# A change to a kernel

A Trainium2 kernel in Tile for eight cores. Each change is traced through the code before it is run; then its result is given, and at the end why.

## The inputs

From the reference program:

~~~python
D_MODEL = 1024
BATCH = 1
SEQ = 512
DEPTH = 2
N_MIXERS = 2
N_MLSTM_LAYERS = (DEPTH + 1) // 2
N_CONV_LAYERS = DEPTH // 2
M_HEADS = 4
M_DV = D_MODEL // M_HEADS
M_DQK = M_DV // 2
M_QK_WIDTH = 2 * M_HEADS * M_DQK
M_V_WIDTH = M_HEADS * M_DV
M_IN_WIDTH = M_QK_WIDTH + M_V_WIDTH + M_V_WIDTH + 2 * M_HEADS
M_CONV_K = 4
M_CHUNK = 64
FGATE_BIAS = 3.0
C_KERNEL = 31
D_FF = 2816
F_CONV_K = 3
EPS = 1e-6
kernel_name = "hybrid_mlstm_conformer_convffn"
_first_inputs = setup_float32
_narrow_inputs = setup_float32
~~~

The reference program's inputs, by name, type and shape, before any split over the cores:

~~~text
x: bfloat16 [1, 512, 1024]
norm_mix: bfloat16 [2, 1024]
norm_ffn: bfloat16 [2, 1024]
norm_final: bfloat16 [1024]
m_w_in: bfloat16 [1, 1024, 3080]
m_conv_w: bfloat16 [1, 4, 1024]
m_conv_b: bfloat16 [1, 1024]
m_b_gates: bfloat16 [1, 8]
m_head_norm: bfloat16 [1, 1024]
m_w_out: bfloat16 [1, 1024, 1024]
c_w_in: bfloat16 [1, 1024, 2048]
c_b_in: bfloat16 [1, 2048]
c_dw_w: bfloat16 [1, 31, 1024]
c_dw_b: bfloat16 [1, 1024]
c_ln_g: bfloat16 [1, 1024]
c_ln_b: bfloat16 [1, 1024]
c_w_out: bfloat16 [1, 1024, 1024]
c_b_out: bfloat16 [1, 1024]
f_w_up: bfloat16 [2, 1024, 5632]
f_conv_w: bfloat16 [2, 3, 5632]
f_conv_b: bfloat16 [2, 5632]
f_w_down: bfloat16 [2, 2816, 1024]
~~~

## The kernel

This version passes the check below. Parts that the changes do not touch are left out, as marked.

~~~python
import math
from concourse import bass, mybir
BF = mybir.dt.bfloat16
F32 = mybir.dt.float32
I16 = mybir.dt.int16
A = mybir.AluOpType
ACT = mybir.ActivationFunctionType
AX = mybir.AxisListType
ALL = ("core_a", "core_b", "hbm")
EPS = 1e-6
D = 1024
KP = (118, 117, 117)
NBANK = 7
NPE = 21
def input_shard_spec():
    return {
        "norm_ffn": (None, ALL),
        "norm_final": (ALL,),
        "m_head_norm": (None, ALL),
        "m_w_out": (None, None, ALL),
        "c_dw_w": (None, None, ALL),
        "c_dw_b": (None, ALL),
# ... lines 23 to 25 left out
        "c_b_out": (None, ALL),
        "f_w_down": (None, None, ALL),
    }
class Lazy:
    def __init__(self, vt, shadow, chain):
        self.vt, self.shadow, self.chain = vt, shadow, chain
    def _with(self, name, *a, **k):
        f = getattr(self.shadow, name)
        return Lazy(self.vt, f(*a, **k), self.chain + [(name, a, k)])
    def __getitem__(self, key):
        return self._with("__getitem__", key)
    def rearrange(self, *a, **k):
        return self._with("rearrange", *a, **k)
    @property
    def shape(self):
        return self.shadow.shape
    @property
    def dtype(self):
        return self.shadow.dtype
    def resolve(self, banks):
        ap = banks[self.vt.bank]
        for name, a, k in self.chain:
            ap = getattr(ap, name)(*a, **k)
        return ap
class VTile:
    def __init__(self):
        self.bank, self.left, self.free_at = None, 0, 0.0
class Op:
    def __init__(self, eng, cost, emits):
        self.eng, self.cost, self.emits = eng, cost, emits
        self.deps, self.succ, self.vts = {}, [], set()
        self.lat, self.bias, self.start, self.end = 0.0, 0.0, None, None
        self.prio = 0.0
        self.send = 0
class Sched:
    XE = 0.17
    def __init__(self, nc, banks, shadow):
        self.nc, self.banks, self.shadow = nc, banks, shadow
        self.ops, self.hist = [], {}
        self.bias = 0.0
        self.grp = None
    def psum(self):
        vt = VTile()
        return Lazy(vt, self.shadow, [])
    def _span(self, ap):
        if isinstance(ap, Lazy):
            return ("ps", id(ap.vt)), 0, 1 << 30
        t = ap.tensor
        isz = 4 if ap.dtype == F32 else 2
        tsz = 4 if t.dtype == F32 else 2
        fs = tsz
        for n in t.shape[1:]:
            fs *= n
        off = ap.offset
        if not isinstance(off, int):
            return t.name, 0, 1 << 30
        lo = (off * isz) % fs
        ext = sum(abs(st) * (n - 1) for st, n in list(ap.ap)[1:])
        return t.name, lo, lo + (ext + 1) * isz
    def _touch(self, op, ap, write):
        if isinstance(ap, Lazy):
            op.vts.add(ap.vt)
        key, lo, hi = self._span(ap)
        h = self.hist.setdefault(key, [])
        for l, r, o, w in h:
            if (w or write) and l < hi and lo < r and o is not op:
                op.deps[o] = True
        if write:
            h[:] = [e for e in h if not (lo <= e[0] and e[1] <= hi and e[2] is not op)]
        h.append((lo, hi, op, write))
    def rec(self, eng, cost, fn, reads, writes):
        op = Op(eng, cost, [fn])
        op.bias = self.bias
        for r in reads:
            self._touch(op, r, False)
        for w in writes:
            self._touch(op, w, True)
        self.ops.append(op)
        return op
    @staticmethod
    def _isap(x):
        return isinstance(x, Lazy) or (hasattr(x, "tensor") and hasattr(x, "ap"))
    def call(self, eng, obj, method, a, k):
        reads, writes = [], []
        for i, x in enumerate(a):
            if self._isap(x):
                (writes if i == 0 else reads).append(x)
        for n, x in k.items():
            if self._isap(x):
                (writes if n in ("out", "accum_out") else reads).append(x)
        cost = self.cost(eng, method, a, k, reads, writes)
        banks = self.banks
        def res(x):
            return x.resolve(banks) if isinstance(x, Lazy) else x
        def fn():
            getattr(obj, method)(*[res(x) for x in a], **{n: res(x) for n, x in k.items()})
        if method == "matmul":
            o = writes[0]
            last = self.grp
            if last and self.ops and self.ops[-1] is last and last.wkey is o.vt and len(last.emits) < 4:
                last.emits.append(fn)
                last.cost += cost
                for r in reads:
                    self._touch(last, r, False)
                last.deps.pop(last, None)
                return last
            op = self.rec(eng, cost, fn, reads, writes)
            op.wkey = o.vt
            self.grp = op
            return op
        return self.rec(eng, cost, fn, reads, writes)
    def cost(self, eng, method, a, k, reads, writes):
        n = 1
        big = max(reads + writes, key=lambda x: self._n(x))
        n = self._n(writes[0])
        if eng == "PE":
            rhs = k["rhs"]
            if rhs.dtype == F32:
                return max(4 * rhs.shape[-1], 450) / 1.95e3
            return max(rhs.shape[-1], 26) / 1.95e3
        if eng == "DVE":
            n = self._n(big) if method in ("tensor_reduce",) else n
            ps = any(isinstance(x, Lazy) for x in reads)
            f32 = any(x.dtype == F32 and self._n(x) > 4 for x in reads)
            if method == "tensor_tensor_scan":
                return 0.06 + 2 * n / 960
            if method == "scalar_tensor_tensor":
                return 0.07 + n / 960 + (0.06 if self._isap(k.get("scalar")) else 0)
            if method == "tensor_tensor":
                return 0.07 + n / 960 * (1 if ps or f32 else 0.5)
            if method == "tensor_reduce":
                return 0.09
            m = 1 if ps else 0.5
            return 0.065 + n / 960 * m + (0.06 if n > 16 and self._isap(k.get("scalar1")) else 0)
        if eng == "ACT":
            c = 0.08 + n / 1400 + (0 if any(isinstance(x, Lazy) for x in reads) else 0.045)
            c += 0.093 * (self._isap(k.get("scale")) + self._isap(k.get("bias")))
            return c + (0.09 if "accum_out" in k else 0)
        if method == "tensor_tensor" and k.get("op") == A.pow:
            return 0.34 + 0.16 * n
        return 0.1 + n * 0.0024
    @staticmethod
    def _n(x):
        n = 1
        for d in x.shape[1:]:
            n *= d
        return n
    def loaded(self, ap, t):
        op = self.rec("LOAD", 0.0, lambda: None, [], [ap])
        op.lat = t
        op.deps.clear()
        return op
    def run(self, dummy):
        ops = self.ops
        for o in ops:
            for d in o.deps:
                d.succ.append(o)
            for vt in o.vts:
                vt.left += 1
        for o in reversed(ops):
            o.prio = o.cost + o.lat + max([s.prio + (self.XE if s.eng != o.eng else 0) for s in o.succ], default=o.bias)
        need = {o: len(o.deps) for o in ops}
        early = {o: 0.0 for o in ops}
        free = {e: 0.0 for e in ("PE", "DVE", "ACT", "Pool", "LOAD", "DMA")}
        free.update(Pool=0.8, ACT=1.6)
        cand = {e: [] for e in free}
        for o in ops:
            if not need[o]:
                cand[o.eng].append(o)
        bank_free = [0.0] * NBANK
        order, left = [], len(ops)
        def bank_time(o):
            t = 0.0
            new = [vt for vt in o.vts if vt.bank is None]
            if new:
                avail = sorted(b for b in bank_free if b is not None)
                if len(avail) < len(new):
                    return None
                t = avail[len(new) - 1]
            return t
        while left:
            best = None
            for e, lst in cand.items():
                pick = None
                t0 = None
                for o in lst:
                    bt = bank_time(o)
                    if bt is None:
                        continue
                    st = max(free[e], early[o], bt)
                    t0 = st if t0 is None else min(t0, st)
                if t0 is None:
                    continue
                for o in lst:
                    bt = bank_time(o)
                    if bt is None:
                        continue
                    st = max(free[e], early[o], bt)
                    if st <= t0 + 0.04 and (pick is None or o.prio > pick[1].prio):
                        pick = (st, o)
                if best is None or pick[0] < best[0]:
                    best = pick
            assert best is not None, "no bank left"
            st, o = best
            cand[o.eng].remove(o)
            for vt in sorted([vt for vt in o.vts if vt.bank is None], key=id):
                b = min((x, i) for i, x in enumerate(bank_free) if x is not None)[1]
                vt.bank = b
                bank_free[b] = None
            o.start = st
            o.end = st + o.cost
            if o.eng != "LOAD":
                free[o.eng] = o.end
            fin = o.end + o.lat
            if o.send:
                d0 = max(o.end + 0.5, free["DMA"])
                free["DMA"] = d0 + o.send / 360e3 + 0.02
                fin = free["DMA"] + 0.5
            for vt in o.vts:
                vt.left -= 1
                if not vt.left:
                    bank_free[vt.bank] = fin + 0.1
            for s in o.succ:
                early[s] = max(early[s], fin + (self.XE if s.eng != o.eng else 0.0))
                need[s] -= 1
                if not need[s]:
                    cand[s.eng].append(s)
            order.append(o)
            left -= 1
        order.sort(key=lambda o: o.start)
        self.order = order
        pe = 1.6
        for o in order:
            if o.eng == "PE":
                gap = o.start - pe
                if pe == 1.6:
                    gap *= 0.6
                if gap > 0.4:
                    for _ in range(int((gap - 0.25) / 0.135)):
                        dummy()
                pe = o.end
            for fn in o.emits:
                fn()
class Eng:
    def __init__(self, sch, name, obj):
        self._s, self._n, self._o = sch, name, obj
    def __getattr__(self, method):
        return lambda *a, **k: self._s.call(self._n, self._o, method, a, k)
def kernel(tc, ins, outs):
    nc = tc.nc
# ... lines 276 to 278 left out
    ):
        banks = [pm.tile([128, 512], F32, name=f"bank{i}") for i in range(NBANK)]
        dum = pm.tile([128, 512], F32, name="dum")
        sch = Sched(nc, [b[:] for b in banks], banks[0][:])
        v, s, g, pe = (Eng(sch, n, o) for n, o in (("DVE", nc.vector), ("ACT", nc.scalar), ("Pool", nc.gpsimd), ("PE", nc.tensor)))
        mm = pe.matmul
        psum = sch.psum
        tiles = {}
        def T(name, shape, dt=F32):
            if name not in tiles:
                tiles[name] = cp.tile(shape, dt, name=name)
            return tiles[name]
        agP = [T(f"agP{h}", [128, 8, 256], BF) for h in range(2)]
# ... lines 292 to 298 left out
        dn = [T(f"dn{l}", [118, 8, 3, 128], BF) for l in range(2)]
        FR = [T(f"FR{l}", [4, 2, 352], BF) for l in range(2)]
        FT = [T(f"FT{l}", [118, 2, 3, 4]) for l in range(2)]
# ... lines 302 to 304 left out
        U = T("U", [128, 542], BF)
# ... lines 306 to 308 left out
        PA = T("PA", [8, 128], BF)
        PB = T("PB", [5, 2, 128], BF)
        PO = T("PO", [4, 128], BF)
        PD = T("PD", [31, 128], BF)
        PC = T("PC", [6, 128], BF)
        bg = T("bg", [128, 8], BF)
        gfin = T("gfin", [128, 128], BF)
# ... lines 316 to 329 left out
        V = T("V", [128, 4, 256], BF)
        kT = T("kT", [128, 512], BF)
        SE = T("SE", [128, 4, 512], BF)
        outq = []
        with tc.collective(replica_groups=[list(range(8))], shared_outs=[b[:] for b in bufs], sems=28) as cc:
            semi = iter(cc.sems)
            def allgather(dst, src, raw=False):
                sem = next(semi)
                def fn():
                    d, r = (dst.bitcast(I16), src.bitcast(I16)) if raw else (dst, src)
                    inc = cc.remote_dma_broadcast_einops(d, r, remote_sem=sem, repeat="R p f -> S p R f")
                    cc.wait_inc(sem, inc, acquire=[dst])
                op = sch.rec("Pool", 0.1, fn, [src], [dst])
                n = 1
                for q in src.shape:
                    n *= q
                op.send = 8 * n * (4 if src.dtype == F32 else 2)
                op.lat = 1.0 + op.send / 360e3
            ET = mybir.EngineType
# ... lines 349 to 358 left out
            nc.vector.tensor_copy(identb[:], identf[:])
            pid = nc.sync.partition_id()
            pida = nc.scalar.partition_id()
            pidv = nc.vector.partition_id()
            pidg = nc.gpsimd.partition_id()
            def load(q, ap, src, t):
                q.dma_start(out=ap, in_=src)
                sch.loaded(ap, t)
            win = ins["m_w_in"][0].rearrange("(k p) c -> p k c", p=128)
            load(nc.scalar, PA[:], ins["norm_mix"][0].rearrange("(k p) -> k p", p=128), 3.5)
            load(nc.scalar, bg[:], ins["m_b_gates"][0:1, :].to_broadcast([128, 8]), 4.5)
            for a in range(4):
                load(nc.sync, x[:, a, :], ins["x"][0, a * 128:(a + 1) * 128, :], 2.9 + 0.77 * a)
            load(nc.sync, wv[:, :, 256:264], win[:, :, 3072:3080], 6.0)
            load(nc.sync, wv[:, :, 0:256], win[:, :, bass.ds((pid // 2) * 256 + 1024, 256)], 7.3)
            hd = (pidg // 2) * 128
            load(nc.gpsimd, PD[:], ins["c_dw_w"][0], 6.0)
            load(nc.gpsimd, PB[0:4], ins["m_conv_w"][0].rearrange("t (u c) -> t u c", u=2)[:, :, bass.ds(hd, 128)], 6.0)
            load(nc.gpsimd, PB[4:5], ins["m_conv_b"][0:1].rearrange("t (u c) -> t u c", u=2)[:, :, bass.ds(hd, 128)], 7.0)
            load(nc.gpsimd, PO[0:1], ins["m_head_norm"][:, :], 7.0)
            load(nc.gpsimd, PO[1:3], ins["norm_ffn"][:, :], 8.0)
            load(nc.gpsimd, PO[3:4], ins["norm_mix"][1:2, bass.ds(pidg * 128, 128)], 8.0)
            nc.gpsimd.affine_select(out=triu[:], in_=triu[:], pattern=[[1, 128]], compare_op=A.is_ge, fill=0.0, base=0, channel_multiplier=-1)
            nc.gpsimd.affine_select(out=maskb[:], in_=maskb[:], pattern=[[1, 128]], compare_op=A.is_ge, fill=1e30, base=0, channel_multiplier=-1)
            load(nc.sync, wq[:, :, 0, :], win[:, :, bass.ds((pid // 2) * 128, 128)], 8.8)
            load(nc.sync, wq[:, :, 1, :], win[:, :, bass.ds((pid // 2) * 128 + 512, 128)], 10.2)
            load(nc.sync, wq[:, :, 2, :], win[:, :, bass.ds(pid * 128 + 2048, 128)], 11.7)
            load(nc.sync, xo[:], ins["x"][0].rearrange("(a p) d -> p a d", p=128)[:, :, bass.ds(pid * 128, 128)], 12.5)
            load(nc.sync, wout[:], ins["m_w_out"][0].rearrange("(k p) c -> p k c", p=128), 14.0)
            def load_ffn(l, t):
                load(nc.sync, FR[l][0:3], ins["f_conv_w"][l].rearrange("t (u c) -> t u c", u=2)[:, :, bass.ds(pid * 352, 352)], t)
                load(nc.sync, FR[l][3:4], ins["f_conv_b"][l:l + 1].rearrange("t (u c) -> t u c", u=2)[:, :, bass.ds(pid * 352, 352)], t)
                wu = ins["f_w_up"][l].rearrange("(k p) (u c) -> p k u c", p=128, u=2)
                for u in range(2):
                    load(nc.sync, up[l][:, :, u, :], wu[:, :, u, bass.ds(pid * 352, 352)], t + 2.2 * u + 2.2)
                wd = ins["f_w_down"][l].rearrange("(r c) d -> c r d", r=8)
                load(nc.sync, dn[l][0:117], wd[0:351].rearrange("(p j) r d -> p r j d", j=3), t + 6.8)
                load(nc.sync, dn[l][117:118, :, 0, :], wd[351:352], t + 6.8)
            load_ffn(0, 15.0)
            load(nc.sync, PC[0:2], ins["c_b_in"][:, :].rearrange("o (u c) -> (o u) c", u=2)[:, bass.ds(pid * 128, 128)], 23.0)
            for i, n in enumerate(("c_dw_b", "c_ln_g", "c_ln_b", "c_b_out")):
                load(nc.sync, PC[2 + i:3 + i], ins[n][:, :], 24.0)
            ci = ins["c_w_in"][0].rearrange("(k p) (u c) -> p k u c", p=128, u=2)
            for u in range(2):
                load(nc.sync, cin[:, :, u, :], ci[:, :, u, bass.ds(pid * 128, 128)], 26.0)
            load(nc.sync, cout[:], ins["c_w_out"][0].rearrange("(k p) c -> p k c", p=128), 27.0)
            load_ffn(1, 28.0)
            load(nc.sync, gfin[:], ins["norm_final"][:].rearrange("(o d) -> o d", o=1).to_broadcast([128, 128]), 36.0)
            def tcols(dst, src, n):
                p = psum()
                mm(p[:, 0:n], lhsT=src, rhs=identb[0:n, 0:n], start=True, stop=True)
                v.tensor_copy(out=dst, in_=p[0:dst.shape[0], 0:n])
            def bcast(col, n):
                p = psum()
                idt = identf if col.dtype == F32 else identb
                for a in range(n):
                    mm(p[:, a * 128:(a + 1) * 128], lhsT=col[:, a:a + 1].to_broadcast([128, 128]), rhs=idt[:], start=True, stop=True)
                return p
            def powmh(out, in_, n):
                g.tensor_tensor(out=out, in0=in_, in1=ndh[:, 0:n], op=A.pow)
# ... lines 419 to 421 left out
            for a in range(4):
                junk = SE[:, 2 * (a % 2):2 * (a % 2) + 2, :].rearrange("p a t -> p (a t)")
                s.activation(out=junk, in_=x[:, a, :], func=ACT.Square, scale=1.0 / 32, accum_out=ssq[:, a:a + 1])
                for kk in range(2):
                    p = psum()
                    for k in range(4):
                        mm(p[:, k * 128:(k + 1) * 128], lhsT=x[:, a, (kk * 4 + k) * 128:(kk * 4 + k + 1) * 128], rhs=identb[:], start=True, stop=True)
                    if not (kk == 1 and a >= 2):
                        v.tensor_tensor(
                            out=hT[:, kk * 4:kk * 4 + 4, 3 + a * 128:3 + (a + 1) * 128],
                            in0=p.rearrange("p (k t) -> p k t", k=4),
                            in1=pa[:, kk * 4:kk * 4 + 4, None].to_broadcast([128, 4, 128]),
                            op=A.mult,
                        )
# ... lines 436 to 454 left out
            GR = T("GR", [128, 4, 8])
# ... lines 456 to 489 left out
            def blocks(h):
                return [(a, max(0, a * 128 - h * 256)) for a in range(2 * h + 2)]
            def expo(h):
                for a, lo in blocks(h):
                    t0 = h * 256 + lo
                    if t0 == a * 128:
                        s.activation(out=E[:, a, t0:t0 + 128], in_=Mm[:, a, :], func=ACT.Exp, scale=-1.0, bias=Al[:, a:a + 1])
                        t0 += 128
                    if t0 < h * 256 + 256:
                        s.activation(out=E[:, a, t0:h * 256 + 256], in_=M[:, t0:h * 256 + 256], func=ACT.Exp, scale=-1.0, bias=Al[:, a:a + 1])
            def qko(h):
                sl = slice(h * 256, h * 256 + 256)
                for i in range(2):
                    p = psum()
                    for k in range(8):
                        mm(p[:, 0:259], lhsT=wq[:, k, i, :], rhs=hT[:, k, h * 256:h * 256 + 259], start=k == 0, stop=k == 7)
                    acc, qs, th = T(f"acc{i}", [128, 256]), T(f"qs{i}", [128, 259]), T(f"th{i}", [128, 256])
                    v.tensor_tensor(out=qs[:], in0=p[:, 0:259], in1=rb0[:, h * 256:h * 256 + 259], op=A.mult)
                    o = i * 5
                    s.activation(out=acc[:], in_=qs[:, 3:259], func=ACT.Identity, scale=pbt[:, o + 3:o + 4], bias=pbt[:, o + 4:o + 5])
                    for t in range(3):
                        v.scalar_tensor_tensor(out=acc[:], in0=qs[:, t:t + 256], scalar=pbt[:, o + t:o + t + 1], in1=acc[:], op0=A.mult, op1=A.add)
                    s.activation(out=th[:], in_=acc[:], func=ACT.Tanh)
                    dst = T(f"q{h}", [128, 256], BF)[:] if i == 0 else kT[:, sl]
                    v.scalar_tensor_tensor(out=dst, in0=th[:], scalar=1.0, in1=acc[:], op0=A.add, op1=A.mult)
                po = psum()
                for k in range(8):
                    mm(po[:, 0:256], lhsT=wq[:, k, 2, :], rhs=hT[:, k, 3 + h * 256:3 + h * 256 + 256], start=k == 0, stop=k == 7)
                os, tho = T("os", [128, 256]), T(f"tho{h}", [128, 256])
                v.tensor_tensor(out=os[:], in0=po[:, 0:256], in1=rb0[:, 3 + h * 256:259 + h * 256], op=A.mult)
                s.activation(out=tho[:], in_=os[:], func=ACT.Tanh, scale=0.5)
            def attn(h):
                q, tho = T(f"q{h}", None), T(f"tho{h}", None)
                bl = blocks(h)
                for a, lo in bl:
                    p = psum()
                    mm(p[:, lo:256], lhsT=kT[:, a * 128:(a + 1) * 128], rhs=q[:, lo:256], start=True, stop=True)
                    v.tensor_tensor(out=SE[:, a, h * 256 + lo:h * 256 + 256], in0=p[:, lo:256], in1=E[:, a, h * 256 + lo:h * 256 + 256], op=A.mult)
                nums, sq = [], []
                for o in range(2):
                    p = psum()
                    for n, (a, lo) in enumerate(bl):
                        mm(p[:, lo:256], lhsT=V[:, a, o * 128:(o + 1) * 128], rhs=SE[:, a, h * 256 + lo:h * 256 + 256], start=n == 0, stop=n == len(bl) - 1, skip_group_check=True)
                    nums.append(p)
                    t = T(f"sq{o}{h}", [128, 256], BF)
                    s.activation(out=t[:], in_=p[:, 0:256], func=ACT.Square)
                    sq.append(t)
                pd = psum()
                for a2 in range(2):
                    a = 2 * h + a2
                    for b in range(a + 1):
                        mm(pd[:, a2:a2 + 1], lhsT=SE[:, b, a * 128:(a + 1) * 128], rhs=onesb[:], start=b == 0, stop=b == a)
                for a2 in range(2):
                    for o in range(2):
                        mm(pd[:, 2 + a2:3 + a2], lhsT=sq[o][:, a2 * 128:(a2 + 1) * 128], rhs=onesb[:], start=o == 0, stop=o == 1)
                dc, mx, rs = T(f"dc{h}", [128, 4]), T(f"mx{h}", [128, 2]), T(f"rs{h}", [128, 2], BF)
                v.tensor_copy(out=dc[:], in_=pd[:, 0:4])
                v.tensor_tensor(out=mx[:], in0=dc[:, 0:2], in1=dc[:, 0:2], op=A.mult)
                v.tensor_tensor(out=mx[:], in0=mx[:], in1=em[:, 2 * h:2 * h + 2], op=A.max)
                v.scalar_tensor_tensor(out=mx[:], in0=mx[:], scalar=256 * EPS, in1=dc[:, 2:4], op0=A.mult, op1=A.add)
                powmh(rs[:], mx[:], 2)
                G, P = T(f"Y{h}", [128, 256]), T(f"P{h}", [128, 256], BF)
                v.scalar_tensor_tensor(out=G[:], in0=tho[:], scalar=1.0, in1=nums[0][:, 0:256], op0=A.add, op1=A.mult)
                pr = bcast(rs, 2)
                v.scalar_tensor_tensor(out=P[:], in0=G[:], scalar=hn8[:, 0:1], in1=pr[:, 0:256], op0=A.mult, op1=A.mult)
                allgather(agP[h][:], P[:])
            def send_x(h, gcol):
                sl = slice(h * 256, h * 256 + 256)
                xg, sq = T(f"xg{h}", [128, 260], BF), T(f"sqx{h}", [128, 256], BF)
                s.activation(out=sq[:], in_=xr[:, sl], func=ACT.Square)
                v.tensor_scalar(out=xg[:, 0:256], in0=xr[:, sl], scalar1=gcol, scalar2=None, op0=A.mult)
                p = psum()
                for a in range(2):
                    mm(p[:, a:a + 1], lhsT=sq[:, a * 128:(a + 1) * 128], rhs=onesb[:], start=True, stop=True)
                v.tensor_copy(out=xg[:, 256:260].bitcast(F32), in_=p[:, 0:2])
                allgather(agX[h][:, :, 2:262], xg[:], raw=True)
            def norm_x(i, h):
                B = agX[h]
                rb = rscale(h)
                if h == 0:
                    v.tensor_copy(out=B[:, :, 0:2], in_=zer[:, 0:16].rearrange("p (k t) -> p k t", k=8))
                else:
                    v.tensor_copy(out=B[:, :, 0:2], in_=halo[i // 2][:])
                for c in range(2):
                    v.tensor_tensor(out=B[:, c * 4:c * 4 + 4, 2:258], in0=B[:, c * 4:c * 4 + 4, 2:258], in1=rb[:, None, :].to_broadcast([128, 4, 256]), op=A.mult)
                if h == 0:
                    v.tensor_copy(out=halo[i // 2][:], in_=B[:, :, 256:258])
            def outproj(h):
                sl = slice(h * 256, h * 256 + 256)
                p = psum()
                for a2 in range(2):
                    a = 2 * h + a2
                    mm(p[:, a2 * 128:(a2 + 1) * 128], lhsT=xo[:, a, :], rhs=identb[:], start=a2 == 0, stop=False, skip_group_check=True)
                for k in range(8):
                    mm(p[:, 0:256], lhsT=wout[:, k, :], rhs=agP[h][:, k, :], start=False, stop=k == 7, skip_group_check=True)
                v.tensor_copy(out=xr[:, sl], in_=p[:, 0:256])
            def ffn_params(l):
                pp = psum()
                for u in range(2):
                    for j in range(3):
                        c = (u * 3 + j) * 4
                        mm(pp[0:KP[j], c:c + 4], lhsT=FR[l][:, u, j::3], rhs=identb[0:4, 0:4], start=True, stop=True)
                v.tensor_scalar(out=FT[l][0:117, 0], in0=pp[0:117, 0:12].rearrange("p (j t) -> p j t", j=3), scalar1=0.5, scalar2=None, op0=A.mult)
                v.tensor_copy(out=FT[l][0:117, 1], in_=pp[0:117, 12:24].rearrange("p (j t) -> p j t", j=3))
                v.tensor_scalar(out=FT[l][96:118, 0, 0], in0=pp[96:118, 0:4], scalar1=0.5, scalar2=None, op0=A.mult)
                v.tensor_copy(out=FT[l][96:118, 1, 0], in_=pp[96:118, 12:16])
            def ffn_up(l, h):
                B = agX[h]
                w = FT[l]
                for j in range(3):
                    n = KP[j]
                    res = []
                    for u in range(2):
                        p = psum()
                        for k in range(8):
                            mm(p[0:n, 0:258], lhsT=up[l][:, k, u, j::3], rhs=B[:, k, 0:258], start=k == 0, stop=k == 7)
                        acc = T(f"facc{u}{h}{j % 2}", [118, 256], F32 if u == 0 else BF)
                        s.activation(out=acc[0:n], in_=p[0:n, 2:258], func=ACT.Identity, scale=w[0:n, u, j, 2:3], bias=w[0:n, u, j, 3:4])
                        for t in range(2):
                            v.scalar_tensor_tensor(out=acc[0:n], in0=p[0:n, t:t + 256], scalar=w[0:n, u, j, t:t + 1], in1=acc[0:n], op0=A.mult, op1=A.add)
                        res.append(acc)
                    th, si, hdn = T(f"fth{h}{j % 2}", [118, 256]), T(f"fsi{h}{j % 2}", [118, 256], BF), T(f"fhd{h}{j}", [118, 256], BF)
                    s.activation(out=th[0:n], in_=res[0][0:n], func=ACT.Tanh)
                    v.scalar_tensor_tensor(out=si[0:n], in0=th[0:n], scalar=1.0, in1=res[0][0:n], op0=A.add, op1=A.mult)
                    v.tensor_tensor(out=hdn[0:n], in0=si[0:n], in1=res[1][0:n], op=A.mult)
                    allgather(agH[h][0:n, j], hdn[0:n])
            def ffn_down0(h):
                sl = slice(h * 256, h * 256 + 256)
                p = psum()
                for j in range(3):
                    for r in range(8):
                        mm(p[:, 0:256], lhsT=dn[0][0:KP[j], r, j, :], rhs=agH[h][0:KP[j], j, r, :], start=j == 0 and r == 0, stop=j == 2 and r == 7)
                v.tensor_tensor(out=xr[:, sl], in0=p[:, 0:256], in1=xr[:, sl], op=A.add)
            pct, pch, lnh = T("pct", [128, 6]), T("pch", [128, 2]), T("lnh", [128, 2])
            def conf_params():
                tcols(pct[:], PC[:], 6)
                v.tensor_scalar(out=pch[:], in0=pct[:, 0:2], scalar1=0.5, scalar2=None, op0=A.mult)
                v.tensor_scalar(out=lnh[:], in0=pct[:, 3:5], scalar1=0.5, scalar2=None, op0=A.mult)
            def rscale(h):
                st, rx, rb = T(f"st{h}", [128, 2]), T(f"rx{h}", [128, 2], BF), T(f"nrb{h}", [128, 256], BF)
                v.tensor_reduce(out=st[:], in_=agX[h][:, :, 258:262].bitcast(F32).rearrange("p r a -> p a r"), op=A.add, axis=AX.X)
                g.tensor_scalar(out=st[:], in0=st[:], scalar1=EPS * D, scalar2=None, op0=A.add)
                powmh(rx[:], st[:], 2)
                p = bcast(rx, 2)
                s.activation(out=rb[:], in_=p[:, 0:256], func=ACT.Copy)
                return rb
            def conf_a(h):
                B = agX[h]
                ps = []
                for u in (1, 0):
                    p = psum()
                    for k in range(8):
                        mm(p[:, 0:256], lhsT=cin[:, k, u, :], rhs=B[:, k, 2:258], start=k == 0, stop=k == 7)
                    ps.append(p)
                rb = rscale(h)
                th, a1 = T(f"cth{h}", [128, 256]), T(f"a1{h}", [128, 256])
                v.tensor_tensor(out=th[:], in0=ps[0][:, 0:256], in1=rb[:], op=A.mult)
                s.activation(out=th[:], in_=th[:], func=ACT.Tanh, scale=0.5, bias=pch[:, 1:2])
                v.tensor_tensor(out=a1[:], in0=ps[1][:, 0:256], in1=rb[:], op=A.mult)
                v.tensor_scalar(out=a1[:], in0=a1[:], scalar1=0.5, scalar2=pch[:, 0:1], op0=A.mult, op1=A.add)
                v.scalar_tensor_tensor(out=U[:, 30 + h * 256:286 + h * 256], in0=th[:], scalar=1.0, in1=a1[:], op0=A.add, op1=A.mult)
            def conf_b(h):
                Y, Yb = T(f"Y{h}", [128, 256]), T(f"Yb{h}", [128, 256], BF)
                p = psum()
                for t in range(NPE):
                    mm(p[:, 0:256], lhsT=diag[:, t, :], rhs=U[:, h * 256 + t:h * 256 + t + 256], start=t == 0, stop=t == NPE - 1)
                s.activation(out=Y[:], in_=U[:, h * 256 + NPE:h * 256 + NPE + 256], func=ACT.Identity, scale=dwt[:, NPE:NPE + 1], bias=pct[:, 2:3])
                for t in range(NPE + 1, 31):
                    v.scalar_tensor_tensor(out=Y[:], in0=U[:, h * 256 + t:h * 256 + t + 256], scalar=dwt[:, t:t + 1], in1=Y[:], op0=A.mult, op1=A.add)
                v.tensor_tensor(out=Y[:], in0=p[:, 0:256], in1=Y[:], op=A.add)
                sq, sc = T(f"sqx{h}", [128, 256], BF), T(f"sc{h}", [128, 4])
                s.activation(out=sq[:], in_=Y[:], func=ACT.Square)
                v.tensor_copy(out=Yb[:], in_=Y[:])
                pd = psum()
                for a in range(2):
                    mm(pd[:, a:a + 1], lhsT=Yb[:, a * 128:(a + 1) * 128], rhs=onesb[:], start=True, stop=True)
                for a in range(2):
                    mm(pd[:, 2 + a:3 + a], lhsT=sq[:, a * 128:(a + 1) * 128], rhs=onesb[:], start=True, stop=True)
                v.tensor_scalar(out=sc[:], in0=pd[:, 0:4], scalar1=1.0 / D, scalar2=None, op0=A.mult)
                allgather(agS[h][:], sc[:])
            def conf_c(h):
                Y = T(f"Y{h}", None)
                st, va, nm = T(f"stc{h}", [128, 4]), T(f"va{h}", [128, 2]), T(f"nm{h}", [128, 2])
                rc = T(f"rc{h}", [128, 6], BF)
                v.tensor_reduce(out=st[:], in_=agS[h][:].rearrange("p r a -> p a r"), op=A.add, axis=AX.X)
                v.scalar_tensor_tensor(out=va[:], in0=st[:, 0:2], scalar=-1.0, in1=st[:, 0:2], op0=A.mult, op1=A.mult)
                v.tensor_tensor(out=va[:], in0=va[:], in1=st[:, 2:4], op=A.add)
                v.tensor_scalar(out=va[:], in0=va[:], scalar1=EPS, scalar2=EPS, op0=A.add, op1=A.max)
                powmh(rc[:, 0:2], va[:], 2)
                v.scalar_tensor_tensor(out=nm[:], in0=st[:, 0:2], scalar=-1.0, in1=rc[:, 0:2], op0=A.mult, op1=A.mult)
                v.tensor_copy(out=rc[:, 2:4], in_=nm[:])
                v.tensor_tensor(out=rc[:, 4:6], in0=nm[:], in1=rc[:, 2:4], op=A.subtract)
                p = bcast(rc, 2)
                p2 = psum()
                for a in range(2):
                    for i in range(2):
                        c = 2 + 2 * i + a
                        mm(p2[:, a * 128:(a + 1) * 128], lhsT=rc[:, c:c + 1].to_broadcast([128, 128]), rhs=identb[:], start=i == 0, stop=i == 1)
                zz, th, z = T(f"a1{h}", None), T(f"cth{h}", None), T(f"z{h}", [128, 256], BF)
                v.tensor_tensor(out=zz[:], in0=Y[:], in1=p[:, 0:256], op=A.mult)
                v.tensor_tensor(out=zz[:], in0=zz[:], in1=p2[:, 0:256], op=A.add)
                s.activation(out=th[:], in_=zz[:], func=ACT.Tanh, scale=lnh[:, 0:1], bias=lnh[:, 1:2])
                v.tensor_scalar(out=zz[:], in0=zz[:], scalar1=lnh[:, 0:1], scalar2=lnh[:, 1:2], op0=A.mult, op1=A.add)
                v.scalar_tensor_tensor(out=z[:], in0=th[:], scalar=1.0, in1=zz[:], op0=A.add, op1=A.mult)
                allgather(agZ[h][:], z[:])
            def conf_d(h):
                sl = slice(h * 256, h * 256 + 256)
                p = psum()
                for k in range(8):
                    mm(p[:, 0:256], lhsT=cout[:, k, :], rhs=agZ[h][:, k, :], start=k == 0, stop=k == 7)
                v.scalar_tensor_tensor(out=xr[:, sl], in0=p[:, 0:256], scalar=pct[:, 5:6], in1=xr[:, sl], op0=A.add, op1=A.add)
            def final(h):
                F = agF[h][:].rearrange("p r (a f) -> p r a f", a=2)
                for a in range(2):
                    xf, st = T(f"xf{h}{a}", [128, 130], BF), T(f"stf{h}{a}", [128, 1])
                    t0 = a * 128
                    p = psum()
                    mm(p[:, 0:128], lhsT=xr[:, h * 256 + t0:h * 256 + t0 + 128], rhs=identf[:], start=True, stop=False)
                    for j in range(3):
                        for r in range(8):
                            mm(p[:, 0:128], lhsT=agH[h][0:KP[j], j, r, t0:t0 + 128], rhs=dn[1][0:KP[j], r, j, :], start=False, stop=j == 2 and r == 7)
                    sq = T(f"sqf{h}{a}", [128, 128], BF)
                    s.activation(out=sq[:], in_=p[:, 0:128], func=ACT.Square, accum_out=st[:])
                    v.scalar_tensor_tensor(out=xf[:, 0:128], in0=p[:, 0:128], scalar=32.0, in1=gfin[:], op0=A.mult, op1=A.mult)
                    v.tensor_copy(out=xf[:, 128:130].bitcast(F32), in_=st[:])
                    allgather(F[:, :, a, :], xf[:], raw=True)
                    st2, rf = T(f"ste{h}{a}", [128, 1]), T(f"rf{h}{a}", [128, 1])
                    v.tensor_reduce(out=st2[:], in_=F[:, :, a, 128:130].bitcast(F32).rearrange("p r o -> p o r"), op=A.add, axis=AX.X)
                    g.tensor_scalar(out=st2[:], in0=st2[:], scalar1=EPS * D, scalar2=None, op0=A.add)
                    powmh(rf[:], st2[:], 1)
                    O = x[:, h * 2 + a, :]
                    sch.bias = 8.0 * (1 - h) + 2.0 * (1 - a)
                    v.tensor_scalar(out=O.rearrange("p (r d) -> p r d", r=8), in0=F[:, :, a, 0:128], scalar1=rf[:], scalar2=None, op0=A.mult)
                    outq.append((h * 2 + a, O))
            qko(0)
            expo(0)
            qko(1)
            expo(1)
            ffn_params(0)
            conf_params()
            ffn_params(1)
            for h in range(2):
                attn(h)
                outproj(h)
                send_x(h, g32[:, 0:1])
                norm_x(0, h)
                ffn_up(0, h)
                ffn_down0(h)
                send_x(h, g32[:, 2:3])
                conf_a(h)
                conf_b(h)
                conf_c(h)
                conf_d(h)
                send_x(h, g32[:, 1:2])
                norm_x(2, h)
                ffn_up(1, h)
                final(h)
            def dummy():
                nc.tensor.matmul(dum[:, 0:256], lhsT=zer[:, 0:128], rhs=zer[:, 0:256], start=True, stop=True)
            sch.run(dummy)
            order.__exit__(None, None, None)
        for a, O in outq:
            nc.sync.dma_start(out=outs[0][0, a * 128:(a + 1) * 128, :], in_=O)
~~~

## The check

Each version is built for the chip and then run in the instruction-level simulator with its race detector on. The run must end, and the outputs must be finite and agree with the reference within bounds. A version can fail by a data race, a semaphore race, a deadlock, NaN or inf, wrong values, a read of memory that it has not written, or a refusal by the build. The simulator fills memory that was never written with NaN and refuses most reads of bytes that still belong to an earlier tile. Tile gives a tile its slot at its first write; tiles of one tag take their slots in the order in which the code first writes them, while other ready work may be reordered; a deadlock over slots is found when the kernel is built.

## Change 1, to the kernel above

~~~diff
--- before.py
+++ after.py
@@ -1,4 +1,5 @@
 import math
+import random
 from concourse import bass, mybir
 BF = mybir.dt.bfloat16
 F32 = mybir.dt.float32
@@ -49,13 +50,14 @@
         return ap
 class VTile:
     def __init__(self):
-        self.bank, self.left, self.free_at = None, 0, 0.0
+        self.bank, self.left, self.users = None, 0, 0
 class Op:
     def __init__(self, eng, cost, emits):
         self.eng, self.cost, self.emits = eng, cost, emits
         self.deps, self.succ, self.vts = {}, [], set()
         self.lat, self.bias, self.start, self.end = 0.0, 0.0, None, None
-        self.prio = 0.0
+        self.prio = self.path = 0.0
+        self.group, self.tanh = "", False
         self.send = 0
 class Sched:
     XE = 0.17
@@ -64,6 +66,7 @@
         self.ops, self.hist = [], {}
         self.bias = 0.0
         self.grp = None
+        self.group = ""
     def psum(self):
         vt = VTile()
         return Lazy(vt, self.shadow, [])
@@ -96,6 +99,7 @@
     def rec(self, eng, cost, fn, reads, writes):
         op = Op(eng, cost, [fn])
         op.bias = self.bias
+        op.group = self.group
         for r in reads:
             self._touch(op, r, False)
         for w in writes:
@@ -133,7 +137,9 @@
             op.wkey = o.vt
             self.grp = op
             return op
-        return self.rec(eng, cost, fn, reads, writes)
+        op = self.rec(eng, cost, fn, reads, writes)
+        op.tanh = k.get("func") == ACT.Tanh
+        return op
     def cost(self, eng, method, a, k, reads, writes):
         n = 1
         big = max(reads + writes, key=lambda x: self._n(x))
@@ -175,87 +181,106 @@
         op.lat = t
         op.deps.clear()
         return op
-    def run(self, dummy):
-        ops = self.ops
-        for o in ops:
+    def prepare(self):
+        for o in self.ops:
             for d in o.deps:
                 d.succ.append(o)
             for vt in o.vts:
-                vt.left += 1
-        for o in reversed(ops):
-            o.prio = o.cost + o.lat + max([s.prio + (self.XE if s.eng != o.eng else 0) for s in o.succ], default=o.bias)
-        need = {o: len(o.deps) for o in ops}
-        early = {o: 0.0 for o in ops}
-        free = {e: 0.0 for e in ("PE", "DVE", "ACT", "Pool", "LOAD", "DMA")}
-        free.update(Pool=0.8, ACT=1.6)
+                vt.users += 1
+        for o in reversed(self.ops):
+            o.path = o.cost + o.lat + max([s.path + (self.XE if s.eng != o.eng else 0) for s in o.succ], default=o.bias)
+    def simulate(self, off, best_end=1e9):
+        ops = self.ops
+        for o in ops:
+            o.prio = o.path + off.get(o.group, 0.0)
+            o.need, o.early = len(o.deps), 0.0
+            for vt in o.vts:
+                vt.bank, vt.left = None, vt.users
+        free = {"PE": 0.0, "DVE": 0.0, "ACT": 1.6, "Pool": 0.8, "LOAD": 0.0}
+        dma = 28.0
         cand = {e: [] for e in free}
         for o in ops:
-            if not need[o]:
+            if not o.need:
                 cand[o.eng].append(o)
         bank_free = [0.0] * NBANK
-        order, left = [], len(ops)
-        def bank_time(o):
-            t = 0.0
-            new = [vt for vt in o.vts if vt.bank is None]
-            if new:
-                avail = sorted(b for b in bank_free if b is not None)
-                if len(avail) < len(new):
-                    return None
-                t = avail[len(new) - 1]
-            return t
-        while left:
+        order, end, table = [], 0.0, False
+        for _ in range(len(ops)):
+            avail = [b for b in bank_free if b is not None]
+            bt0 = min(avail) if avail else None
             best = None
             for e, lst in cand.items():
+                t0, sts = 1e9, []
+                fe = free[e]
+                for o in lst:
+                    st = o.early if o.early > fe else fe
+                    if e == "PE" and any(vt.bank is None for vt in o.vts):
+                        if bt0 is None:
+                            continue
+                        if bt0 > st:
+                            st = bt0
+                    if st < t0:
+                        t0 = st
+                    sts.append((st, o))
                 pick = None
-                t0 = None
-                for o in lst:
-                    bt = bank_time(o)
-                    if bt is None:
-                        continue
-                    st = max(free[e], early[o], bt)
-                    t0 = st if t0 is None else min(t0, st)
-                if t0 is None:
-                    continue
-                for o in lst:
-                    bt = bank_time(o)
-                    if bt is None:
-                        continue
-                    st = max(free[e], early[o], bt)
+                for st, o in sts:
                     if st <= t0 + 0.04 and (pick is None or o.prio > pick[1].prio):
                         pick = (st, o)
-                if best is None or pick[0] < best[0]:
+                if pick and (best is None or pick[0] < best[0]):
                     best = pick
-            assert best is not None, "no bank left"
+            if best is None:
+                return None
             st, o = best
             cand[o.eng].remove(o)
-            for vt in sorted([vt for vt in o.vts if vt.bank is None], key=id):
-                b = min((x, i) for i, x in enumerate(bank_free) if x is not None)[1]
-                vt.bank = b
-                bank_free[b] = None
+            for vt in o.vts:
+                if vt.bank is None:
+                    b = min((x, i) for i, x in enumerate(bank_free) if x is not None)[1]
+                    vt.bank = b
+                    bank_free[b] = None
             o.start = st
             o.end = st + o.cost
+            if o.tanh and not table:
+                table = True
+                o.end += 1.28
             if o.eng != "LOAD":
                 free[o.eng] = o.end
             fin = o.end + o.lat
             if o.send:
-                d0 = max(o.end + 0.5, free["DMA"])
-                free["DMA"] = d0 + o.send / 360e3 + 0.02
-                fin = free["DMA"] + 0.5
+                dma = max(o.end + 0.25, dma) + o.send / 360e3 + 0.02
+                fin = dma + 0.4
+            elif o.eng != "LOAD":
+                end = max(end, o.end)
+                if end > best_end:
+                    return None
             for vt in o.vts:
                 vt.left -= 1
                 if not vt.left:
                     bank_free[vt.bank] = fin + 0.1
             for s in o.succ:
-                early[s] = max(early[s], fin + (self.XE if s.eng != o.eng else 0.0))
-                need[s] -= 1
-                if not need[s]:
+                e = fin + (self.XE if s.eng != o.eng else 0.0)
+                if e > s.early:
+                    s.early = e
+                s.need -= 1
+                if not s.need:
                     cand[s.eng].append(s)
             order.append(o)
-            left -= 1
-        order.sort(key=lambda o: o.start)
-        self.order = order
+        return end
+    def search(self, rounds):
+        rng = random.Random(1)
+        groups = sorted({o.group for o in self.ops})
+        best_off, best = {}, self.simulate({})
+        assert best is not None, "no bank left"
+        for _ in range(rounds):
+            off = dict(best_off)
+            for g in rng.sample(groups, rng.choice((1, 1, 2, 3, 6))):
+                off[g] = off.get(g, 0.0) + rng.gauss(0, 5)
+            end = self.simulate(off, best)
+            if end is not None and end < best:
+                best_off, best = off, end
+        assert self.simulate(best_off) == best
+        return best
+    def issue(self, dummy):
         pe = 1.6
-        for o in order:
+        for o in sorted(self.ops, key=lambda o: o.start):
             if o.eng == "PE":
                 gap = o.start - pe
                 if pe == 1.6:
@@ -385,15 +410,25 @@
             load(nc.sync, wq[:, :, 2, :], win[:, :, bass.ds(pid * 128 + 2048, 128)], 11.7)
             load(nc.sync, xo[:], ins["x"][0].rearrange("(a p) d -> p a d", p=128)[:, :, bass.ds(pid * 128, 128)], 12.5)
             load(nc.sync, wout[:], ins["m_w_out"][0].rearrange("(k p) c -> p k c", p=128), 14.0)
+            def load_down(l, load, *a):
+                wd = ins["f_w_down"][l].rearrange("(r c) d -> c r d", r=8)
+                q, t = a
+                load(q, dn[l][0:117], wd[0:351].rearrange("(p j) r d -> p r j d", j=3), t)
+                load(q, dn[l][117:118, :, 0, :], wd[351:352], t)
+            def late_loads():
+                def late(q, ap, src, t):
+                    op = sch.rec("ACT", 0.06, lambda: q.dma_start(out=ap, in_=src), [agP[1][:]], [ap])
+                    op.lat = t
+                load_down(1, late, nc.scalar, 5.0)
+                late(nc.scalar, gfin[:], ins["norm_final"][:].rearrange("(o d) -> o d", o=1).to_broadcast([128, 128]), 5.0)
             def load_ffn(l, t):
                 load(nc.sync, FR[l][0:3], ins["f_conv_w"][l].rearrange("t (u c) -> t u c", u=2)[:, :, bass.ds(pid * 352, 352)], t)
                 load(nc.sync, FR[l][3:4], ins["f_conv_b"][l:l + 1].rearrange("t (u c) -> t u c", u=2)[:, :, bass.ds(pid * 352, 352)], t)
                 wu = ins["f_w_up"][l].rearrange("(k p) (u c) -> p k u c", p=128, u=2)
                 for u in range(2):
                     load(nc.sync, up[l][:, :, u, :], wu[:, :, u, bass.ds(pid * 352, 352)], t + 2.2 * u + 2.2)
-                wd = ins["f_w_down"][l].rearrange("(r c) d -> c r d", r=8)
-                load(nc.sync, dn[l][0:117], wd[0:351].rearrange("(p j) r d -> p r j d", j=3), t + 6.8)
-                load(nc.sync, dn[l][117:118, :, 0, :], wd[351:352], t + 6.8)
+                if l == 0:
+                    load_down(l, load, nc.sync, t + 6.8)
             load_ffn(0, 15.0)
             load(nc.sync, PC[0:2], ins["c_b_in"][:, :].rearrange("o (u c) -> (o u) c", u=2)[:, bass.ds(pid * 128, 128)], 23.0)
             for i, n in enumerate(("c_dw_b", "c_ln_g", "c_ln_b", "c_b_out")):
@@ -403,7 +438,6 @@
                 load(nc.sync, cin[:, :, u, :], ci[:, :, u, bass.ds(pid * 128, 128)], 26.0)
             load(nc.sync, cout[:], ins["c_w_out"][0].rearrange("(k p) c -> p k c", p=128), 27.0)
             load_ffn(1, 28.0)
-            load(nc.sync, gfin[:], ins["norm_final"][:].rearrange("(o d) -> o d", o=1).to_broadcast([128, 128]), 36.0)
             def tcols(dst, src, n):
                 p = psum()
                 mm(p[:, 0:n], lhsT=src, rhs=identb[0:n, 0:n], start=True, stop=True)
@@ -596,9 +630,11 @@
             def ffn_up(l, h):
                 B = agX[h]
                 w = FT[l]
+                base = sch.group
                 for j in range(3):
                     n = KP[j]
                     res = []
+                    sch.group = f"{base}.{j}"
                     for u in range(2):
                         p = psum()
                         for k in range(8):
@@ -700,7 +736,9 @@
                 v.scalar_tensor_tensor(out=xr[:, sl], in0=p[:, 0:256], scalar=pct[:, 5:6], in1=xr[:, sl], op0=A.add, op1=A.add)
             def final(h):
                 F = agF[h][:].rearrange("p r (a f) -> p r a f", a=2)
+                base = sch.group
                 for a in range(2):
+                    sch.group = f"{base}.{a}"
                     xf, st = T(f"xf{h}{a}", [128, 130], BF), T(f"stf{h}{a}", [128, 1])
                     t0 = a * 128
                     p = psum()
@@ -721,32 +759,42 @@
                     sch.bias = 8.0 * (1 - h) + 2.0 * (1 - a)
                     v.tensor_scalar(out=O.rearrange("p (r d) -> p r d", r=8), in0=F[:, :, a, 0:128], scalar1=rf[:], scalar2=None, op0=A.mult)
                     outq.append((h * 2 + a, O))
-            qko(0)
-            expo(0)
-            qko(1)
-            expo(1)
-            ffn_params(0)
-            conf_params()
-            ffn_params(1)
+            def stage(name, fn, *a):
+                sch.group = name
+                fn(*a)
             for h in range(2):
-                attn(h)
-                outproj(h)
-                send_x(h, g32[:, 0:1])
-                norm_x(0, h)
-                ffn_up(0, h)
-                ffn_down0(h)
-                send_x(h, g32[:, 2:3])
-                conf_a(h)
-                conf_b(h)
-                conf_c(h)
-                conf_d(h)
-                send_x(h, g32[:, 1:2])
-                norm_x(2, h)
-                ffn_up(1, h)
-                final(h)
+                stage(f"qko{h}", qko, h)
+                stage(f"expo{h}", expo, h)
+            stage("par", ffn_params, 0)
+            stage("par", conf_params)
+            stage("par", ffn_params, 1)
+            for h in range(2):
+                for n, fn, a in (
+                    ("attn", attn, (h,)),
+                    ("out", outproj, (h,)),
+                    ("x0", send_x, (h, g32[:, 0:1])),
+                    ("n0", norm_x, (0, h)),
+                    ("up0", ffn_up, (0, h)),
+                    ("dn0", ffn_down0, (h,)),
+                    ("x1", send_x, (h, g32[:, 2:3])),
+                    ("ca", conf_a, (h,)),
+                    ("cb", conf_b, (h,)),
+                    ("cc", conf_c, (h,)),
+                    ("cd", conf_d, (h,)),
+                    ("x2", send_x, (h, g32[:, 1:2])),
+                    ("n2", norm_x, (2, h)),
+                    ("up1", ffn_up, (1, h)),
+                    ("fin", final, (h,)),
+                ):
+                    stage(f"{n}{h}", fn, *a)
+                    if n == "attn" and h == 1:
+                        sch.group = "late"
+                        late_loads()
             def dummy():
                 nc.tensor.matmul(dum[:, 0:256], lhsT=zer[:, 0:128], rhs=zer[:, 0:256], start=True, stop=True)
-            sch.run(dummy)
+            sch.prepare()
+            sch.search(150)
+            sch.issue(dummy)
             order.__exit__(None, None, None)
         for a, O in outq:
             nc.sync.dma_start(out=outs[0][0, a * 128:(a + 1) * 128, :], in_=O)
~~~

### Trace

1. The diff, hunk by hunk.
   - `import random`.
   - `VTile` gets `users` and `Op` gets `path`, `group` and `tanh`. `Sched` gets `group`, and `rec` copies it.
   - `call` sets `op.tanh` on ops that are not matmuls.
   - `run` is split into `prepare`, `simulate`, `search` and `issue`. These touch start times, the emission order and the seven PSUM banks.
   - `load_down` and `late_loads` are new. `dn[1]` (two pieces) and `gfin` become recorded ACT ops that issue on `nc.scalar`. `load_ffn` loads `dn` only for `l == 0`, and the old sync load of `gfin` goes.
   - `ffn_up` and `final` set group names.
   - The stage list is rewritten, with `late_loads()` after `attn` when `h == 1`. The tail calls `prepare`, `search(150)` and `issue`.

2. Can the split scheduler place two live PSUM values in one bank? Only ops with `e == "PE"` wait for a bank. Every `psum()` value is first touched by `mm`, so its bank is None only at a PE op. A matmul op, merged or not, carries one `VTile`, because merging requires `last.wkey is o.vt`. One free bank, `bt0 = min(avail)`, is therefore enough. The pick takes the lowest `bank_free`, whose time is at most `st`. A bank returns only when `vt.left` reaches 0, at `fin + 0.1`, so the next owner starts later. Bank sharing closes.

3. Is state reset between the 150 trials? `simulate` sets `o.need`, `o.early`, `vt.bank` and `vt.left = vt.users` for every op. `succ` and `users` are filled once in `prepare`, and `path` is not rewritten. The random generator has a fixed seed, and trials differ only in `off`. The last call repeats `best_off`, so banks and starts belong to the winner and `== best` compares equal sums. A trial that returns None leaves partial state, which that last call overwrites. This closes. Whether the first trial finds banks cannot be counted by hand; the assert would stop the build otherwise.

4. Can `sorted(self.ops, key=lambda o: o.start)` emit a consumer before its producer? A successor has `early >= fin`, and every emitting op has positive cost (the late ops cost 0.06). LOAD ops cost 0 but emit an empty lambda. A tie between dependent emitting ops cannot occur. Emission follows the recorded dependencies, whatever they are.

5. Semaphores: `allgather` takes `next(semi)` while recording. Per `h` there is 1 for `agP`, 3 for `send_x`, 6 for `ffn_up`, 1 in `conf_b`, 1 in `conf_c` and 2 in `final`. That is 14, so 28 in all against `sems=28`. No semaphore is added or shared by the change.

6. Could a new order expose a remote write over `agX[0]` while a peer's halo copy still reads it? The next send into `agX[0]` follows `ffn_down0(0)`, which needs all three `agH` pieces from every peer. The halo copy is not on that data path, so only its place in the DVE queue protects it. The copy is ready as soon as the second multiply of `norm_x` ends, before the up matmuls deliver, and its path runs through the second half. A late place is unlikely but not excluded by a printed line. This stays a possibility.

7. The new DMA operands: `load_down(1, late, nc.scalar, 5.0)` unpacks `q, t`. The first piece writes `dn[1][0:117]` from `wd[0:351]`, shape [117, 8, 3, 128], and the second writes partition 117, j = 0. The Trainium skill's DMA page allows plain loads issued from ACT. The destinations are SBUF. Form and shapes close.

8. Who writes `dn[1]` and `gfin` before their first read? `load_ffn(1, 28.0)` now stops at `if l == 0:`, so it writes only `FR[1]` and `up[1]`. The sync load of `gfin` is deleted. The only printed writers left are the three `late` ops. `dn` and `gfin` are made by `T`, which only allocates. Lines 349 to 358, among others, are left out; no printed line shows an initial fill.

9. When are the late ops recorded? Run the stage loop. With `h = 0` it records attn, out, x0, n0, up0, dn0, x1, ca, cb, cc, cd, x2, n2, up1 and fin. The test `n == "attn" and h == 1` is false on every one of these trips. With `h = 1`, attn is recorded and then `late_loads()` runs. So `final(0)` is recorded first. It contains `rhs=dn[1][0:KP[j], r, j, :]` in 24 matmuls for each of two `a`, and `in1=gfin[:]`.

10. Does the scheduler's history still put the load first? For `final(0)`, `_touch(op, dn[1], False)` looks in `hist` for that tensor and finds no write entry, so no dependency on a load is made. Each read is appended to the history. Later `late` calls `sch.rec("ACT", 0.06, ..., [agP[1][:]], [ap])`. There `_touch(op, ap, True)` meets those reads, the condition `(w or write)` is true and the ranges overlap, so `op.deps[o] = True` for them. The load is recorded as a write after read: it must follow the `final(0)` matmuls.

11. Can the search reverse this? Offsets alter only priority. `need` counts the late op's deps, so the late op is a candidate only after those readers are scheduled, and its start lies after theirs. For `dn[1]`, `issue` therefore always emits the `final(0)` matmuls before the `dma_start`. The same holds for `gfin` and the `scalar_tensor_tensor` with `in1=gfin[:]`. Tile derives its order from that emission, so the DMA is held behind the reads and not the reverse. No cycle arises: `final(0)` does not need the late op, and `agP[1]` comes from `attn(1)`, which does not need it either.

12. What follows at the first read? On the `j = 0`, `r = 0` trip for `h = 0`, `a = 0`, the matmul reads `dn[1][0:118, 0, 0, :]` with no write before it. Those bytes are unwritten or, if the place was used earlier, another tile's. NaN would follow through `p` into `xf` and the outputs, but the read comes first. `final(1)` is recorded after the late ops and is ordered correctly.

13. Weighing: step 6 is only possible, while steps 9 to 11 hold for every schedule the search can return. Bank handling, semaphores and DMA operands close. The forecast is that the kernel fails at a read of `dn[1]` or `gfin` in `final(0)` before anything has written it; NaN in the outputs is the second way it might show.

Verdict before the run: it reads memory that it has not written, or goes out of bounds (chance of passing: 3 in 100).

### Result

The version read memory that it had not written, or went out of bounds.

~~~text
concourse.bass_interp.WorkerFailure: Worker process crashed during simulation: 1 (exit code 1), 2 (exit code 1), 8 (exit code 1)
Worker 1 raised RuntimeError: Attempt to read data for sbuf tensor dn1_123 (id: 21) accessed memory that's uninitialized
(The other workers' errors are in this exception's `raised`, and on stderr.)
~~~

## Trying a fix

Steps 8 to 12 found this: `dn1_123` is `dn[1]`, which workers 1, 2 and 8 may read in `final(0)` before `late` is recorded; only worker 1's text is shown. Recording after `attn(0)`, gated by `agP[0]`, puts all three loads, `gfin` included, first.

~~~diff
--- before.py
+++ after.py
@@ -418,5 +418,5 @@
             def late_loads():
                 def late(q, ap, src, t):
-                    op = sch.rec("ACT", 0.06, lambda: q.dma_start(out=ap, in_=src), [agP[1][:]], [ap])
+                    op = sch.rec("ACT", 0.06, lambda: q.dma_start(out=ap, in_=src), [agP[0][:]], [ap])
                     op.lat = t
                 load_down(1, late, nc.scalar, 5.0)
@@ -788,5 +788,5 @@
                 ):
                     stage(f"{n}{h}", fn, *a)
-                    if n == "attn" and h == 1:
+                    if n == "attn" and h == 0:
                         sch.group = "late"
                         late_loads()
~~~

Each late op now follows the gather into `agP[0]`, and both `final` calls find its write in the history, so every order of the search emits the load first. No cycle, tile or semaphore is added. The new edges alter the schedule, so an exhausted bank list or a fault of order hidden by the early crash, as in step 6, remains possible but unlikely. Chance of passing: 88 in 100.

The patched version passed the check.

The run confirms that recording the three loads before `final(0)` cures the fault; a chip was not tried. The patch gives up the place after `agP[1]`. The forecast's "Each late op now follows the gather into `agP[0]`" holds only for planned start and emission: the `dma_start` does not touch `agP[0]`, so Tile makes it wait for no gather. Recording `attn(1)` earlier might keep `agP[1]`.

## Why change 1 failed

The rule comes from the kernel's own `Sched` code: `_touch` orders two ops that overlap, at least one of them writing, by the order in which they are recorded, and offsets of the search cannot turn such an edge round. Before the change the sync loads were issued directly, ahead of every recorded op's emission, and `loaded` recorded their writes before `final(0)`. A chip would multiply whatever SBUF held by then, so it is harmed too.

The trace in hindsight. The forecast was right. Steps 8 to 11 decided it: the removed sync loads, the `h == 1` recording point, and the write that becomes a write after read. Recounted: 14 gathers per `h` and 28 in all; 24 matmuls per `a` on `dn[1]`.

Step 8 mentions left-out lines, but the first run settles that bytes of `dn[1]` were read before anything had filled them. Step 3's unknown first trial is settled by that run too, since the build produced a program and the assert did not stop it. Step 2's bank claim is not tested by that run, which stopped early; the patched version keeps the same `simulate` and passed. Step 6 left the halo copy against peers' sends as a possibility; the patched version keeps that code and passed the race detector with its own schedule. The load of `gfin` had the same slip, and the patched version records it before both `final` calls.

To carry over. When a load becomes an op in a scheduler that takes dependencies from recording order, check that it is recorded before the first recorded reader, on the first loop trip too; recorded later, it is ordered after that reader.
